# A change to a kernel

A Trainium2 kernel in raw Bass. Each change is traced through the code before it is run; then its result is given, and at the end why.

## The inputs

From the reference program:

~~~python
D_MODEL = 2048
BATCH = 1
SEQ = 512
DEPTH = 1
DEC_BATCH = 8
DEC_SEQ = 8
PAST_LEN = 4096
PAGE_SIZE = 128
MIX_WIDTH = D_MODEL
GLA_WIDTH = 3 * MIX_WIDTH // 8
ML_WIDTH = 3 * MIX_WIDTH // 8
S5_WIDTH = MIX_WIDTH - GLA_WIDTH - ML_WIDTH
GLA_HEADS = 6
GLA_DV = GLA_WIDTH // GLA_HEADS
GLA_DK = GLA_DV // 2
GLA_RANK = 16
GLA_TAU = 16.0
GLA_CHUNK = 16
ML_HEADS = 6
ML_DH = ML_WIDTH // ML_HEADS
ML_CHUNK = 64
S5_CH = 16
S5_GROUPS = S5_WIDTH // S5_CH
S5_P = 64
PEER_HEADS = 8
PEER_DQ = 256
N_KEYS = 128
N_EXPERTS = N_KEYS * N_KEYS
PEER_TOPK = 16
PEER_BLOCK = 64
NORM_EPS = 1e-6
IN_SPLITS = (GLA_HEADS * GLA_DK, GLA_HEADS * GLA_DK, GLA_WIDTH, GLA_WIDTH, GLA_RANK,
             ML_WIDTH, ML_WIDTH, ML_WIDTH, ML_WIDTH, ML_HEADS, ML_HEADS, S5_WIDTH)
IN_COLS = 2 * GLA_HEADS * GLA_DK + 2 * GLA_WIDTH + GLA_RANK + 4 * ML_WIDTH + 2 * ML_HEADS + S5_WIDTH
kernel_name = 'hymba_gla_mlstm_s5_peer_adaln_step'
~~~

The reference program's inputs, by name, type and shape:

~~~text
x_prompt: float32 [1, 512, 2048]
x_sample: float32 [8, 8, 2048]
state_gla: float32 [1, 8, 6, 64, 128]
state_mlstm_c: float32 [1, 8, 6, 128, 128]
state_mlstm_n: float32 [1, 8, 6, 128]
state_mlstm_m: float32 [1, 8, 6]
state_s5_re: float32 [1, 8, 32, 64]
state_s5_im: float32 [1, 8, 32, 64]
c_prompt: float32 [1, 2048]
c_sample: float32 [8, 2048]
w_ada: float32 [1, 2048, 12288]
b_ada: float32 [1, 12288]
norm_gain: float32 [1, 2, 2048]
w_in: float32 [1, 2048, 5916]
gla_w_gate_up: float32 [1, 16, 384]
gla_b_gate: float32 [1, 384]
gla_norm_gain: float32 [1, 768]
ml_b_igate: float32 [1, 6]
ml_b_fgate: float32 [1, 6]
ml_norm_gain: float32 [1, 768]
s5_lambda_re: float32 [1, 32, 64]
s5_lambda_im: float32 [1, 32, 64]
s5_log_dt: float32 [1, 32]
s5_b_re: float32 [1, 32, 64, 16]
s5_b_im: float32 [1, 32, 64, 16]
s5_c_re: float32 [1, 32, 16, 64]
s5_c_im: float32 [1, 32, 16, 64]
s5_d: float32 [1, 32, 16]
s5_w_glu: float32 [1, 512, 512]
s5_b_glu: float32 [1, 512]
s5_norm_gain: float32 [1, 512]
w_out: float32 [1, 2048, 2048]
peer_w_q: float32 [1, 2048, 2048]
peer_sub_keys: float32 [1, 8, 2, 128, 128]
peer_u: float32 [1, 16384, 2048]
peer_v: float32 [1, 16384, 2048]
final_gain: float32 [2048]
~~~

## The kernel

This version passes the check below. Parts that the changes do not touch are left out, as marked.

~~~python
from contextlib import ExitStack
import numpy as np
import concourse.bass as bass
from concourse import mybir
ALU = mybir.AluOpType
ACT = mybir.ActivationFunctionType
AX = mybir.AxisListType
F32 = mybir.dt.float32
F32R = mybir.dt.float32r
U32 = mybir.dt.uint32
I32 = mybir.dt.int32
P = 128
D = 2048
KC = D // P
NSEQ, SLEN = 8, 8
TP, TS = 512, NSEQ * SLEN
T = TP + TS
HALF = T // 2
NT = 5
# ... lines 20 to 26 left out
PH, NK, TOPK = 8, 128, 16
TBLK = 32
TD = 384
RND = 8
# ... lines 31 to 33 left out
WT = 256
NCOND = 1 + NSEQ
Z_GG, Z_MO, Z_SU, Z_GQ, Z_GK, Z_MQ, Z_MK, Z_N = 0, 6, 12, 16, 19, 22, 28, 34
V_NG1, V_NG2, V_FG, V_BADA, V_GG, V_MG, V_SG, V_BGLU, V_SD, V_BG, V_LRE, V_LIM, V_LDT, V_N = (
# ... lines 38 to 42 left out
class Chain:
    def __init__(self, eng, sem):
        self.eng, self.sem, self.n, self.loop = eng, sem, 0, None
# ... lines 46 to 51 left out
    def enter(self, i, per):
        self.loop, self.start, self.per = i * per, self.n, per
    def leave(self, count):
        assert self.n - self.start == self.per, (self.n - self.start, self.per)
        self.n, self.loop = self.start + self.per * count, None
def build(nc, a, o):
    ctx = ExitStack()
    with ctx:
        def sb(name, cols, dt=F32, rows=P):
            return ctx.enter_context(nc.sbuf_tensor(name, [rows, cols], dt))
        def sem(name):
            return ctx.enter_context(nc.semaphore(name))
        ident, ones, iota = sb("ident", P), sb("ones", P), sb("iota", P)
        vec = sb("vec", V_N)
        modT = sb("modT", 96 * NCOND)
        siluc = sb("siluc", KC * NCOND)
        scaleg = sb("scaleg", KC * NCOND)
# ... lines 69 to 76 left out
        rstd = sb("rstd", T)
        gate_tmp = sb("gate_tmp", TS)[:, :]
        attw = sb("attw", 4 * P + 2 * TS)
        ada_rows = sb("ada_rows", 2 * WT)
        silu32, fold9 = sb("silu32", KC * 32), sb("fold9", 16)
        AR = 46720
        arena_at = nc.sbuf_base
        arena = sb("arena", AR)
        def rounded(name, off, n):
            assert off + n <= AR
            return nc.alloc_sbuf_tensor_at(name, [P, n], F32R, offset=arena_at + 4 * off)
        def at(off, n, rows=P):
            assert off + n <= AR
            return arena[0:rows, off:off + n]
        HT, RING, ZF = 0, KC * T, KC * T + 2 * KC * WT
        MV = ZF + Z_N * T
        SM = MV + NT * 768
        GV = SM + 3 * T
        MO = ZF + Z_MO * T
# ... lines 96 to 101 stand in the diff
        sq = at(GV, 2 * T).rearrange("p (b t) -> p b t", t=T)
        gvT, mvT = (at(x, NT * 768).rearrange("p (n c) -> p n c", c=768) for x in (GV, MV))
        wsmall = at(GV + 2 * T, KC * 70).rearrange("p (c n) -> p c n", n=70)
        rows = at(SM, 3 * T).rearrange("p (r t) -> p r t", t=T)
        mixT = zF[:, 0:KC, :]
# ... lines 107 to 116 left out
        g_wgu = rstd[0:16, 0:384]
# ... lines 118 to 135 left out
        m_h = [zF[:, Z_MQ + h, :] for h in range(HEADS)]
        assert r2 + 516 + 2064 + 384 + 2048 <= RING
        def raw_head(c):
            return zF[:, Z_MQ + c - 6] if c >= 6 else zF[:, (Z_GK if c % 2 else Z_GQ) + c // 2]
        n_sq = at(0, 2 * T).rearrange("p (b t) -> p b t", t=T)
        n_rs = at(2 * T, 2 * T).rearrange("p (b t) -> p b t", t=T)
# ... lines 142 to 149 left out
        assert LATE + 10752 <= SM
# ... lines 151 to 156 left out
        s_rhos = at(MO + 2880, 72)
        s_rhosm = at(MO + 2952, 72)
        s_gl = zF[:, Z_SU:Z_SU + 4, :]
# ... lines 160 to 166 stand in the diff
        U0 = 2 * KC * T
        blk_raw = [at(U0 + 2 * D * s, D) for s in range(3)]
        blk_lo = [rounded(f"blk_lo{s}", U0 + 2 * D * s, D) for s in range(3)]
        blk_hi = [rounded(f"blk_hi{s}", U0 + 2 * D * s + D, D) for s in range(3)]
# ... lines 171 to 174 left out
        p_sc = at(C0, NT * 2 * PH * NK).rearrange("p (n c k) -> p n c k", n=NT, k=NK)
        R1 = C0 + NT * 2 * PH * NK
        p_keys = at(R1, 2 * PH * NK).rearrange("p (c n) -> p c n", n=NK)
# ... lines 178 to 196 left out
        stage = [at(C0 + s * NK * TBLK, NK * TBLK).rearrange("p (i t) -> p i t", t=TBLK) for s in range(2)]
# ... lines 198 to 213 left out
        xfin = at(10240, KC * T).rearrange("p (c t) -> p c t", t=T)
        sqf = at(26624, 2 * T).rearrange("p (b t) -> p b t", t=T)
        smp = at(28160, 4 * TS).rearrange("p (c b t) -> p c b t", c=4, t=SLEN)
        PS = ctx.enter_context(nc.psum_tensor("PS", [P, 4096], F32))
        def bank(n, lo=0, cols=512, rows_=P, base=0):
            return PS[base:base + rows_, 512 * n + lo:512 * n + lo + cols]
        def tail(pair):
            return bank(5, 192, TS) if pair == 1 else bank(1, TS * pair, TS)
        def flat(pair, cols=T):
            return PS[:, 1024 * pair:1024 * pair + cols]
        def split(pair):
            return PS[:, 1024 * pair:1024 * pair + 1024].rearrange("p (b t) -> p b t", b=2)[:, :, 0:HALF]
        def halves(ap):
            return ap.rearrange("p (b t) -> p b t", b=2)
        def seqs(ap):
            return ap.rearrange("p (b t) -> p b t", t=SLEN)
        gd = nc.dram_tensor("gate_scratch", (P, TD // TBLK, NK, TBLK), F32, kind="Internal").ap()
        ad = nc.dram_tensor("activation_scratch", (P, NK, T), F32, kind="Internal").ap()
        xd = nc.dram_tensor("x_scratch", (P, KC, T), F32, kind="Internal").ap()
        act_table = ad.rearrange("p i (t o) -> (p i t) o", o=1)
        v_table = a["peer_v"].rearrange("i p d -> (i p) d")
        cond_in, x_in, small_in = sem("cond_in"), sem("x_in"), sem("small_in")
        ring_in = [sem(f"ring{s}_in") for s in range(2)]
# ... lines 237 to 241 left out
        mod1_made = sem("mod1_made")
        ada_made, ada_out, ada_turned = sem("ada_made"), sem("ada_out"), sem("ada_turned")
        prod_made, prod_out = sem("prod_made"), sem("prod_out")
# ... lines 245 to 251 stand in the diff
                                                               sem("gla_sm"), sem("gla_att"), sem("gla_attw"))
        gla_oout, gla_kvs, gla_states = sem("gla_oout"), sem("gla_kvs"), sem("gla_states")
        ml_state_in = [sem(f"ml_state{k}_in") for k in range(2)]
# ... lines 255 to 262 left out
        hn_gate, hn_sq, hn_sum, hn_ms, hn_root, hn_out = (sem("hn_gate"), sem("hn_sq"), sem("hn_sum"), sem("hn_ms"),
                                                          sem("hn_root"), sem("hn_out"))
# ... lines 265 to 267 left out
        s5_exp, s5_dt, s5_sum = sem("s5_exp"), sem("s5_dt"), sem("s5_sum")
        gla_oatt, s5_ldt = sem("gla_oatt"), sem("s5_ldt")
        s5_bu, s5_buout, s5_h, s5_y, s5_yout = (sem("s5_bu"), sem("s5_buout"), sem("s5_h"), sem("s5_y"),
# ... lines 271 to 278 stand in the diff
        oh_made, g_made, g_out = sem("oh_made"), sem("g_made"), sem("g_out")
        g_saved = [sem(f"stage{k}_saved") for k in range(2)]
        blk_in = [sem(f"blk{k}_in") for k in range(3)]
# ... lines 282 to 286 left out
        ev_hi_made, ev_lo_made, co_made, co_hi_made, co_lo_made = (sem("ev_hi_made"), sem("ev_lo_made"), sem("co_made"),
                                                                   sem("co_hi_made"), sem("co_lo_made"))
        ev_made, vp_made, acc_made = sem("ev_made"), sem("vp_made"), sem("acc_made")
# ... lines 290 to 296 stand in the diff
        A_END = [16 * (1 + len([n for n in range(NQ, NB_ALL) if n % 3 == k])) for k in range(3)]
        def co_step(n):
            if n < RND:
# ... lines 300 to 305 left out
        TILES = ([("f", n) for n in F_TILES[0:5]] + [("v", n) for n in V_TILES[0:3]] + [("f", n) for n in F_TILES[5:14]]
# ... lines 307 to 311 left out
        Y_Z, Y_ADA, Y_OUT, Y_END = 16, 16 + len(TILES), 48 + len(TILES), 56 + len(TILES)
        def ring_fills(y):
            return 16 * (y // 2 + 1)
# ... lines 315 to 323 left out
        def _(sp):
            def spent(y):
# ... lines 326 to 329 left out
                if y < Y_OUT:
                    return ada_made, 16 + y - Y_ADA + 1
                return prod_made, 2 * (y - Y_OUT) + 2
            def load(y):
# ... lines 334 to 340 left out
                elif y < Y_OUT:
                    w = a["w_ada"][16 + y - Y_ADA]
                else:
                    w = a["w_out"][y - Y_OUT]
                sp.dma_start(ring[y % 2], w.rearrange("p (c n) -> p c n", c=KC)).then_inc(ring_in[y % 2], 16)
            sp.dma_start(siluc[:, :], a["cT"]).then_inc(cond_in, 16)
            sp.dma_start(vec[:, :], a["vecs"]).then_inc(small_in, 16)
            sp.dma_start(gbias[:, :], a["gate_bias"]).then_inc(small_in, 16)
            sp.dma_start(m0[:, :], a["m0"]).then_inc(small_in, 16)
            sp.dma_start(xT, a["xT"]).then_inc(x_in, 16)
# ... lines 351 to 353 left out
            for lo, n, dst in ((0, 16, 0), (16, 6, 32), (22, 6, 64)):
                sp.dma_start(wsmall[:, :, dst:dst + n],
# ... lines 356 to 359 left out
            for k in range(2):
                for g in range(2):
                    sp.dma_start(s_B[64 * g:64 * g + 64, k, :, 16 * g:16 * g + 16], a["s5_b"][k, g]).then_inc(s5_in, 16)
# ... lines 363 to 369 stand in the diff
                if h >= 2:
                    sp.wait_ge(ml_stored[h % 2], 64 * (h // 2))
                cs = m_Cs[:, h % 2]
                sp.dma_start(cs[:, :, 0:P], a["state_c"][:, h].rearrange("b k v -> k b v")).then_inc(ml_state_in[h % 2], 16)
                sp.dma_start(cs[:, :, P], a["state_n"][h], allow_slow_non_contiguous=True).then_inc(ml_state_in[h % 2], 16)
            def store_ml(h):
                sp.wait_ge(ml_head, h + 1)
                cs = m_Cs[:, h % 2]
                sp.dma_start(o["c_p"][h], m_C[:, 3, 0:P]).then_inc(ml_stored[h % 2], 16)
                sp.dma_start(o["n_p"][:, h:h + 1], m_C[:, 3, P:P + 1], allow_slow_non_contiguous=True).then_inc(ml_stored[h % 2], 16)
                sp.dma_start(o["c_s"][:, h].rearrange("b k v -> k b v"), cs[:, :, 0:P]).then_inc(ml_stored[h % 2], 16)
                sp.dma_start(o["n_s"][h], cs[:, :, P], allow_slow_non_contiguous=True).then_inc(ml_stored[h % 2], 16)
# ... lines 382 to 394 left out
            load(Y_OUT)
            load(Y_OUT + 1)
            for k in range(2):
                sp.wait_ge(ml_stored[k], 64 * HEADS // 2)
            sp.wait_ge(m_stored, 32)
# ... lines 400 to 413 stand in the diff
                load_block(a["w_q"][n], n, n)
            for n in range(3, NQ + 2):
                sp.wait_ge(blk_made, n - 2)
                load_block(a["w_q"][n] if n < NQ else a["peer_ut"][n - NQ], n, n % 3)
            with sp.Fori(0, (NB_ALL - NQ - 2) // 3) as i:
# ... lines 419 to 443 left out
            for k in range(3, UNITS):
                load_value(k)
                for q in range(2, NK // 4):
# ... lines 447 to 453 stand in the diff
            sp.wait_ge(y_out, 64)
        @block.gpsimd
        def _(pool):
# ... lines 457 to 459 left out
            pool.affine_select(out=ident[:, :], in_=ident[:, :], compare_op=ALU.not_equal, fill=1.0, base=0,
# ... lines 461 to 463 left out
            step(pool.tensor_tensor(fold9[:, 0:NCOND], ident[:, 0:NCOND], ident[:, 32:32 + NCOND], ALU.add))
            step(pool.tensor_tensor(fold9[:, 0:NCOND], fold9[:, 0:NCOND], ident[:, 64:64 + NCOND], ALU.add))
            step(pool.tensor_tensor(fold9[:, 0:NCOND], fold9[:, 0:NCOND], ident[:, 96:96 + NCOND], ALU.add))
            pool.iota(iota[:, :], [[1, P]], base=0, channel_multiplier=0,
# ... lines 468 to 474 left out
            def keep(ap, pattern, mult, fill=0.0, base=0):
                step(pool.affine_select(out=ap, in_=ap, compare_op=ALU.is_ge, fill=fill, base=base,
# ... lines 477 to 481 left out
            keep(seqs(scap[:, :]), [[-SLEN, NSEQ], [0, SLEN]], 1, -BIG)
# ... lines 483 to 507 left out
            for p in range(3):
                if p:
                    pool.wait_ge(gla_stored, 32 * p)
                pool.dma_start(g_S0, a["state_gla"].rearrange("b (p q) v -> p q b v", q=P)[p]).then_inc(gla_state_in, 16)
                pool.wait_ge(gla_states, p + 1)
                pool.dma_start(o["gla_p"].rearrange("(p q) v -> p q v", q=P)[p], g_S[:, 0, :]).then_inc(gla_stored, 16)
                pool.dma_start(o["gla_s"].rearrange("b (p q) v -> p q b v", q=P)[p], g_S0).then_inc(gla_stored, 16)
            pool.wait_ge(gla_stored, 96)
            pool.wait_ge(s5_stored, 32)
            for h in range(HEADS):
                cs = m_Cs[:, h % 2]
# ... lines 519 to 522 left out
                pool.tensor_copy(m_nbs, cs[:, :, P:P + 1].broadcast_to([P, NSEQ, P])).then_inc(ml_spread, 1)
                pool.wait_ge(ml_kw, h + 1)
                pool.tensor_tensor(m_kwm, m_kw[0:TS, 4:5, :].broadcast_to([TS, NSEQ, P]),
                                   segm[:, :].unsqueeze(2).broadcast_to([TS, NSEQ, P]), ALU.mult).then_inc(ml_spread, 1)
            pool.wait_ge(norm_made, 2)
            step(pool.iota(tcol[:, 0:1], [[0, 1]], base=TD, channel_multiplier=1, allow_small_or_imprecise_dtypes=True))
            for h in range(2):
                step(pool.iota(tcol[TS * h:TS * h + TS, 1:2], [[0, 1]], base=TP, channel_multiplier=1,
                               allow_small_or_imprecise_dtypes=True))
            pool.sem_inc(cols_made, 1)
            def act_column(k, s):
                dst, idx = ((act3, aidx3), (act4, aidx4))[k]
                pool.indirect_dma_start(out=dst[:, s:s + 1], out_offset=None, in_=act_table,
                                        in_offset=bass.IndirectOffsetOnAxis(ap=idx[:, s:s + 1], axis=0)
                                        ).then_inc(act_in[k], 16)
            def value_rows(s):
# ... lines 539 to 541 left out
                pool.indirect_dma_start(out=v_rows[s % ROWS], out_offset=None, in_=v_table,
                                        in_offset=bass.IndirectOffsetOnAxis(ap=idx, axis=0)
# ... lines 544 to 556 left out
        def _(act):
            step = Chain(act, act_step)
            def square_chunks(src, dst, n0):
                for c in range(KC):
# ... lines 561 to 566 stand in the diff
                        act.wait_ge(ada_made, i * 2 + (s + 1))
                        act.wait_ge(ada_turned, i * 2 + (s + 1))
                        act.activation(ada_rows[:, WT * s:WT * s + WT], bank(2 * s + 1, 0, WT),
                                       ACT.Copy).then_inc(ada_out, 1)
            def ada_tile_out(u):
                act.wait_ge(ada_made, 16 + u + 1)
                act.wait_ge(ada_turned, 16 + u + 1)
                act.activation(ada_rows[:, WT * (u % 2):WT * (u % 2) + WT], bank(3, 0, WT),
                               ACT.Copy).then_inc(ada_out, 1)
            def root(n0):
                act.wait_ge(ms_made, n0 + 1)
                act.activation(rstd[:, :], rstd[:, :], ACT.Sqrt).then_inc(root_made, 1)
# ... lines 579 to 582 left out
            act.activation(silu32[:, :].rearrange("p (c n) -> p c n", n=32)[:, :, 0:NCOND],
                           siluc[:, :].rearrange("p (c n) -> p c n", n=NCOND), ACT.Silu).then_inc(silu_made, 1)
            act.wait_ge(x_in, 16)
            square_chunks(xT, sq, 0)
# ... lines 587 to 589 left out
            act.wait_ge(small_in, 48)
            act.activation(s_par[:, 0], vec[:, V_LDT:V_LDT + 16], ACT.Exp).then_inc(s5_ldt, 1)
# ... lines 592 to 597 left out
            act.activation(rows[0:16, 0], PS[0:16, 3072:3072 + T], ACT.Copy).then_inc(small_out, 1)
            act.activation(rows[0:HEADS, 1], PS[32:32 + HEADS, 3072:3072 + T], ACT.Identity,
# ... lines 600 to 602 left out
            def s5_turned():
                for k in range(2):
                    act.wait_ge(s5_bt, k + 1)
                    act.activation(s_BT[:, k].rearrange("p q c -> p (q c)"), bank(2 + k), ACT.Copy).then_inc(s5_ready, 1)
# ... lines 607 to 621 left out
            def gla_keys():
                for n in range(NT):
                    nr = P if n < 4 else TS
                    act.wait_ge(gla_tr, n + 1)
                    act.activation(g_kd[0:nr, n, :], bank(2 + n, 0, 384, nr), ACT.Copy).then_inc(gla_ktok, 1)
            def gla_values(p):
                act.wait_ge(gla_oatt, NT * (p + 1))
                for hh, zc in ((0, Z_GQ), (1, Z_GK)):
                    step(act.activation(zF[:, zc + p, 0:TP], bank(4 + hh), ACT.Copy))
                    act.activation(zF[:, zc + p, TP:T], bank(2 + hh, 256, TS), ACT.Copy).then_inc(gla_oout, 1)
            def ml_logs():
                act.wait_ge(gla_stored, 96)
# ... lines 634 to 645 left out
            def job_out(job, u):
# ... lines 647 to 649 left out
                if kind == "f":
                    act.activation(zF[:, 2 * n + j // 2, HALF * (j % 2):HALF * (j % 2) + HALF], bank(job % 2, 0, HALF),
                                   ACT.Copy).then_inc(z_out, 1)
                else:
                    nr = P if j < 4 else TS
                    lo = WT * (n % 3)
                    act.activation((gvT if n < 3 else mvT)[0:nr, j, lo:lo + WT], bank(job % 2, 0, WT, nr),
                                   ACT.Copy).then_inc(z_out, 1)
            for u in range(len(TILES)):
                for job in range(FIRST[u], FIRST[u + 1]):
                    if job == FIRST[11]:
                        act.wait_ge(s5_yout, 20)
                    if job == FIRST[17] - 2:
                        act.wait_ge(gla_stored, 96)
# ... lines 664 to 680 left out
            for h in range(HEADS):
                act.wait_ge(ml_bc, h + 1)
                act.activation(m_E[:, 0:TP], bank(2), ACT.Copy)
                act.activation(m_E[:, TP:T], tail(1), ACT.Copy).then_inc(ml_floor, 1)
# ... lines 685 to 690 left out
            act.activation(zF[:, Z_GG:Z_GG + 6], zF[:, Z_GG:Z_GG + 6], ACT.Silu).then_inc(hn_gate, 1)
            act.activation(zF[:, Z_MO:Z_MO + 6], zF[:, Z_MO:Z_MO + 6], ACT.Sigmoid).then_inc(hn_gate, 1)
# ... lines 693 to 696 left out
            for c in range(12 + 1):
# ... lines 698 to 701 left out
                if c >= 1:
                    act.wait_ge(hn_ms, c)
                    act.activation(n_rs[:, (c - 1) % 2], n_rs[:, (c - 1) % 2], ACT.Sqrt).then_inc(hn_root, 1)
                    if c <= 8:
                        ada_tile_out(24 + c - 1)
            act.wait_ge(s5_yout, 20)
            act.activation(s_gl, s_gl, ACT.Gelu_apprx_tanh).then_inc(s5_gelu, 1)
# ... lines 709 to 718 stand in the diff
            act.wait_ge(norm_made, 2)
            act.activation(h_hi[:, :], h2T[:, :], ACT.Copy).then_inc(h_hi_made, 1)
            def high(n, k, fills):
                act.wait_ge(blk_in[k], fills)
                act.activation(blk_hi[k][:, :], blk_raw[k], ACT.Copy).then_inc(blk_hi_made, 1)
            def query_out(n, k):
                act.wait_ge(blk_made, n + 1)
                act.wait_ge(sc_made, n + 1)
                act.activation(p_qT[:, k, T:T + TS], split(k)[:, 1, HALF - TS:HALF], ACT.Copy)
                act.activation(halves(p_qT[:, k, 0:T]), split(k), ACT.Copy).then_inc(blk_out, 1)
            def gelu_out(n, k, uses):
                act.wait_ge(blk_made, n + 1)
                act.wait_ge(a_saved[k], uses)
                act.activation(halves(actv[:, k]), split(k), ACT.Gelu_apprx_tanh).then_inc(blk_out, 1)
            def save(n, k):
                act.wait_ge(blk_out, n + 4)
                act.dma_start(ad[:, n - NQ] if isinstance(n, int) else ad[:, bass.ds(n - NQ, 1), :].rearrange("p b t -> p (b t)"),
# ... lines 736 to 749 left out
            with act.Fori(0, NQ // 3) as i:
# ... lines 751 to 754 left out
            for n in range(NQ + 1, GB + 1):
# ... lines 756 to 761 left out
                if at_ == 0 and 0 <= t < 3:
                    act.wait_ge(sel_tr, t + 1)
                    act.activation(p_selT[:, :, P * t:P * t + P], bank(6, 0, 384).rearrange("p (r t) -> p r t", r=3),
                                   ACT.Copy).then_inc(sel_out, 1)
            with act.Fori(0, GL) as w:
                for u in range(16):
# ... lines 768 to 771 left out
                    act.activation(stage[k][:, :, 4 * (u % 8):4 * (u % 8) + 4].rearrange("p i t -> p t i"),
                                   bank(6 + u % 2).rearrange("p (t i) -> p t i", i=P), ACT.Copy).then_inc(g_out, 1)
# ... lines 774 to 792 left out
            def value_high(k):
# ... lines 794 to 796 left out
                act.activation(ev_hi[k % HIS][:, :], ev_raw[k % RAWS], ACT.Copy).then_inc(ev_hi_made, 1)
# ... lines 798 to 817 left out
            for c in range(KC):
                act.wait_ge(fin_made, c // 4 + 1)
                if c >= 2:
                    act.wait_ge(sq_used, 2 * KC + c - 1)
                act.activation(sqf[:, c % 2], xfin[:, c], ACT.Square).then_inc(sq_made, 1)
            root(2)
        @block.vector
        def _(dve):
            step = Chain(dve, dve_step)
            tt, ts, stt = dve.tensor_tensor, dve.tensor_scalar, dve.scalar_tensor_tensor
            mod = modT[:, :].rearrange("p (c n) -> p c n", n=NCOND)
            sc9 = scaleg[:, :].rearrange("p (c n) -> p c n", n=NCOND)
            def modulation(c0, n, at_, turns):
                dve.wait_ge(ada_turned, turns + 2)
                return tt(mod[:, c0:c0 + n], at_.rearrange("p (c n) -> p c n", n=NCOND),
                          vec[:, V_BADA + c0:V_BADA + c0 + n].unsqueeze(2).broadcast_to([P, n, NCOND]), ALU.add)
            def modulation_late(g):
                return modulation(32 + 16 * g, 16, bank(3, WT, 16 * NCOND), 16 + 8 * (g + 1))
            def inverse_root(n0, pair):
                dve.wait_ge(sq_used, KC * (n0 + 1))
                ts(rstd[:, :], flat(pair), 1.0 / D, EPS, ALU.mult, ALU.add).then_inc(ms_made, 1)
                dve.wait_ge(root_made, n0 + 1)
                step(dve.reciprocal(rstd[:, :], rstd[:, :]))
            def modulated(hT, src, gain, shift, scale):
                step(stt(sc9, mod[:, scale:scale + KC], 1.0,
                         vec[:, gain:gain + KC].unsqueeze(2).broadcast_to([P, KC, NCOND]), ALU.add, ALU.mult))
                step(tt(hT, src, rstd[:, :].unsqueeze(1).broadcast_to([P, KC, T]), ALU.mult))
                for c in range(KC):
                    ins = ts(hT[:, c, 0:TP], hT[:, c, 0:TP], sc9[:, c, 0:1], mod[:, shift + c, 0:1], ALU.mult, ALU.add)
                step(ins)
                hs = hT[:, :, TP:T].rearrange("p c (b t) -> p c b t", t=SLEN)
# ... lines 849 to 854 stand in the diff
            dve.wait_ge(small_in, 48)
            inverse_root(0, 3)
            ins = modulation(0, 32, bank(4, 0, 288), 16)
            step(ins)
            modulated(hT, xT, V_NG1, 0, 16).then_inc(norm_made, 1)
            dve.wait_ge(norm_made, 1)
            par = [s_par[:, k] for k in range(16)]
            lre, lim = vec[:, V_LRE:V_LRE + 16], vec[:, V_LIM:V_LIM + 16]
# ... lines 863 to 866 left out
            step(ts(par[11], par[11], ROUNDER, None, ALU.subtract))
            step(stt(par[12], par[11], -TWO_PI_HI, par[2], ALU.mult, ALU.add))
            step(stt(par[12], par[11], -TWO_PI_LO, par[12], ALU.mult, ALU.add))
# ... lines 870 to 872 left out
            step(tt(par[12], par[12], par[11], ALU.subtract))
# ... lines 874 to 882 left out
            step(ts(par[12], par[6], 1.0, None, ALU.subtract))
# ... lines 884 to 926 left out
            for i in range(20):
# ... lines 928 to 979 left out
                if sample:
                    step(dve.tensor_copy(s_hn[:, 0, 4 * q:4 * q + 4, :], s_h[:, 0, :, SLEN - 1:TS:SLEN]))
                    dve.tensor_copy(s_hn[:, 1, 4 * q:4 * q + 4, :], s_h[:, 1, :, SLEN - 1:TS:SLEN]).then_inc(s5_h, 1)
# ... lines 983 to 1019 left out
            for p in range(3):
                dve.wait_ge(gla_kv, p + 1)
                if p:
                    dve.wait_ge(gla_oatt, NT * p)
                    dve.wait_ge(gla_stored, 32 * p)
# ... lines 1025 to 1030 left out
                dve.wait_ge(gla_state_in, 16 * (p + 1))
                tt(g_S0m, g_S0, g_sc[:, 0, p, 16:24].unsqueeze(2).broadcast_to([P, NSEQ, P]), ALU.mult)
                dve.wait_ge(gla_ktok, NT)
                tt(g_kdm, g_kd[0:TS, 4:5, P * p:P * p + P].broadcast_to([TS, NSEQ, P]),
                   segm[:, :].unsqueeze(2).broadcast_to([TS, NSEQ, P]), ALU.mult).then_inc(gla_sm, 1)
# ... lines 1036 to 1047 left out
                tt(g_S0, g_S0, PS[:, 3072:4096].rearrange("p (n c) -> p n c", c=P), ALU.add).then_inc(gla_states, 1)
# ... lines 1049 to 1079 left out
            cols = bank(0, 0, 60).rearrange("p (k n h) -> p k n h", k=2, h=H6)
# ... lines 1081 to 1084 left out
            for h in range(HEADS):
                cs = m_Cs[:, h % 2]
# ... lines 1087 to 1107 left out
                for n in range(1, 4):
                    src = bank(7, 129 * n, 129) if n < 3 else bank(5, 0, 129)
                    step(stt(m_C[:, n], m_C[:, n - 1], m_dec[:, h, n:n + 1], src, ALU.mult, ALU.add))
                step(dve.tensor_copy(m_nb, m_C[:, 0:3, P:P + 1].broadcast_to([P, 3, P])))
# ... lines 1112 to 1119 left out
                stt(m_E[:, 0:TP], bank(2), -1.0, m_E[:, 0:TP], ALU.mult, ALU.max)
                step(stt(m_E[:, TP:T], tail(1), -1.0, m_E[:, TP:T], ALU.mult, ALU.max))
# ... lines 1122 to 1126 left out
                for b in range(NSEQ):
                    ins = stt(cs[:, b], cs[:, b], m_dec[:, h, 4 + b:5 + b], bank((4, 6, 7)[b // 3], 129 * (b % 3), 129),
                              ALU.mult, ALU.add)
                ins.then_inc(ml_head, 1)
            modulation_late(2).then_inc(mod1_made, 1)
            dve.wait_ge(hn_gate, 2)
            def head_out(c):
# ... lines 1134 to 1140 stand in the diff
                dve.wait_ge(hn_sum, c + 1)
                ts(n_rs[:, c % 2], flat(2 * (c % 2)), 1.0 / P, EPS, ALU.mult, ALU.add).then_inc(hn_ms, 1)
                if c:
# ... lines 1144 to 1146 left out
            dve.wait_ge(s5_gelu, 1)
            for m in range(4):
                dve.wait_ge(s5_sig, m + 1)
# ... lines 1150 to 1180 stand in the diff
            dve.wait_ge(h_hi_made, 1)
            tt(h_lo[:, :], h2T[:, :], h_hi[:, :].bitcast(F32), ALU.subtract).then_inc(h_lo_made, 1)
            def low(n, k):
                dve.wait_ge(blk_hi_made, n + 1)
                tt(blk_lo[k][:, :], blk_raw[k], blk_hi[k][:, :].bitcast(F32), ALU.subtract).then_inc(blk_lo_made, 1)
            def score_out(c):
                dve.wait_ge(sc_made, c + 4)
                cs = slice(c, c + 1) if isinstance(c, int) else bass.ds(c, 1)
                dve.tensor_copy(p_sc[:, 0:4, cs, :].rearrange("p n c k -> p n (c k)"),
                                bank(6).rearrange("p (n k) -> p n k", k=NK)).then_inc(sc_out, 1)
                dve.tensor_copy(p_sc[:, 4, cs, :].rearrange("p c k -> p (c k)"), bank(7, 0, NK)).then_inc(sc_out, 1)
            low(0, 0)
            low(1, 1)
            with dve.Fori(0, NQ // 3) as i:
# ... lines 1195 to 1204 left out
            dve.wait_ge(sc_out, 4 * PH + 2)
# ... lines 1206 to 1209 left out
            for n in range(NT):
                for c in range(2 * PH):
                    ins = best16(p_sv[:, c // 2, c % 2], p_siu[:, c], p_sc[:, n, c], p_rep[:, 0:NK])
# ... lines 1213 to 1225 left out
                tt(p_tv, p_tv, mx.unsqueeze(2).broadcast_to([P, PH, TOPK]), ALU.subtract).then_inc(soft_in, 1)
# ... lines 1227 to 1302 left out
            def coefficient_low(n):
                dve.wait_ge(co_hi_made, n + 1)
                tt(co_lo[n % COS][:, :], ag_acts[n // 4 % 2][:, TD * (n % 4):TD * (n % 4) + TD],
                   co_hi[n % COS][:, :].bitcast(F32), ALU.subtract).then_inc(co_lo_made, 1)
            def add_half(m):
                for c in range(RND):
# ... lines 1309 to 1312 left out
                    dst, src = acc[:, RND * (m % 2) + c], bank((c + 6) % 8, 0, TD)
                    ins = dve.tensor_copy(dst, src) if m < 2 else tt(dst, dst, src, ALU.add)
                    ins.then_inc(acc_made, 1)
            def add_rows(s):
# ... lines 1317 to 1321 left out
                dst = acc_rows[1] if s < 64 else acc_rows[0]
                dve.wait_ge(rows_in[s % ROWS], 16 * (s // ROWS + 1))
                if s in (0, 64):
                    ins = ts(dst, v_rows[s % ROWS], col, None, ALU.mult)
                else:
                    dve.wait_ge(rows_used, s)
                    ins = stt(dst, v_rows[s % ROWS], col, dst, ALU.mult, ALU.add)
# ... lines 1329 to 1336 left out
            for k in range(2, UNITS):
                value_low(k)
                for q in range(2, NK // 4):
                    if co_step(4 * q) - 2 == k:
                        coefficients(q)
                for n in range(3, NK):
                    if co_step(n) == k:
                        coefficient_low(n)
                if k % RND == 2 and k > RND:
                    add_half(k // RND - 1)
# ... lines 1347 to 1353 stand in the diff
            dve.wait_ge(acc_made, 2 * NK)
            for q in range(4):
                if q >= 2:
                    for c in range(4 * q, 4 * q + 4):
                        stt(xfin[:, c, 0:TD], acc[:, c], mod[:, 80 + c, 0:1], xfin[:, c, 0:TD], ALU.mult, ALU.add)
                dve.wait_ge(sp_turned, 4 * q + 4)
                ps = PS[:, 1024 * (q % 3):1024 * (q % 3) + 1024].rearrange("p (c t) -> p c t", c=4)
                step(tt(smp, ps[:, :, P:P + TS].rearrange("p c (b t) -> p c b t", t=SLEN),
                        mod[:, 80 + 4 * q:84 + 4 * q, 1:NCOND].unsqueeze(3).broadcast_to([P, 4, NSEQ, SLEN]), ALU.mult))
                for j in range(4):
                    c = 4 * q + j
                    stt(xfin[:, c, TD:TP], ps[:, j, 0:P], mod[:, 80 + c, 0:1], xfin[:, c, TD:TP], ALU.mult, ALU.add)
                tt(xfin[:, 4 * q:4 * q + 4, TP:T], xfin[:, 4 * q:4 * q + 4, TP:T],
                   smp.rearrange("p c b t -> p c (b t)"), ALU.add).then_inc(fin_made, 1)
                dve.wait_ge(fin_made, q + 1)
            inverse_root(2, 3)
            for c in range(KC):
                ins = stt(xfin[:, c], xfin[:, c], vec[:, V_FG + c:V_FG + c + 1], rstd[:, :], ALU.mult, ALU.mult)
                if c % 4 == 3:
                    ins.then_inc(y_made, 1)
        @block.tensor
        def _(pe):
            mm = pe.matmul
            def sum_squares(src, n0, pair):
                pe.wait_ge(consts_made, 3)
                for c in range(KC):
                    pe.wait_ge(sq_made, n0 * KC + c + 1)
                    for lo, w in ((0, TP), (TP, TS)):
                        ins = mm(flat(pair)[:, lo:lo + w], ones[:, :], src[:, c % 2, lo:lo + w],
# ... lines 1383 to 1395 left out
            def ada_tile(u):
# ... lines 1397 to 1401 left out
                if u < 32:
                    y = Y_ADA + u
                    pe.wait_ge(ring_in[y % 2], ring_fills(y))
# ... lines 1405 to 1409 left out
            with pe.Fori(0, 8) as i:
                for s in range(2):
                    pe.wait_ge(ring_in[s], i * 16 + 16)
# ... lines 1413 to 1419 left out
            for lo, w in ((0, TP), (TP, TS)):
                for c in range(KC):
                    ins = mm(PS[0:70, 3072 + lo:3072 + lo + w], wsmall[:, c, :], hT[:, c, lo:lo + w],
# ... lines 1423 to 1431 left out
            def s5_inputs(i):
# ... lines 1433 to 1436 left out
                for k in range(2):
                    for j in range(4):
                        r = slice(32 * j, 32 * j + 32)
                        ins = mm(bank(2 + j, P * k, w), s_BT[r, k, q], zF[r, Z_SU + q, lo:lo + w],
                                 start=True, stop=True)
                ins.then_inc(s5_bu, 1)
            def s5_outputs(i):
# ... lines 1444 to 1448 left out
                for j in range(4):
                    for k in range(2):
                        ins = mm(bank(6 + i % 2, 0, w, 32, 32 * j), s_CT[:, k, 4 * q + j, :], s_hs[i % 2][:, k, j, 0:w],
# ... lines 1452 to 1458 stand in the diff
                    for lo, w in ((0, TP), (TP, TS)):
                        ins = mm(flat(p + 1)[:, lo:lo + w], g_wgu[:, P * p:P * p + P], rows[0:16, 0, lo:lo + w],
# ... lines 1461 to 1482 left out
            def gla_scores(p, n):
# ... lines 1484 to 1486 left out
                for hh in range(2):
                    r = slice(GDK * hh, GDK * hh + GDK)
                    ins = mm(bank(2 + 4 * (n % 2) + hh, 0, w, w), zF[r, Z_GK + p, P * n:P * n + w], zF[r, Z_GQ + p, P * n:P * n + w],
# ... lines 1490 to 1551 left out
            for u in range(len(TILES)):
# ... lines 1553 to 1555 left out
                pe.wait_ge(ring_in[y % 2], ring_fills(y))
# ... lines 1557 to 1586 left out
            for h in range(HEADS):
# ... lines 1588 to 1621 left out
                for pair, vv, st in ((0, mvT[0:TS, 4, v], lambda b: m_Cs[:, h % 2, b, 0:P]),
# ... lines 1623 to 1625 left out
                    for b in range(NSEQ):
                        ins = mm(out[:, SLEN * b:SLEN * b + SLEN], st(b), m_qw[:, TP + SLEN * b:TP + SLEN * b + SLEN],
# ... lines 1628 to 1636 left out
            for c in range(12):
# ... lines 1638 to 1640 left out
                for lo, w in ((0, TP), (TP, TS)):
                    ins = mm(flat(2 * (c % 2))[:, lo:lo + w], ones[:, :], n_sq[:, c % 2, lo:lo + w], start=True, stop=True)
# ... lines 1643 to 1648 left out
            for m in range(4):
                for lo, w in ((0, TP), (TP, TS)):
                    for c in range(4):
                        ins = mm(flat(m)[:, lo:lo + w], s_wg[:, c, P * m:P * m + P], s_gl[:, c, lo:lo + w],
                                 start=c == 0, stop=c == 3)
                ins.then_inc(s5_glu, 1)
            pe.wait_ge(s5_sig, 5)
            for lo, w in ((0, TP), (TP, TS)):
# ... lines 1657 to 1679 stand in the diff
                hi = blk_hi[k][:, :].rearrange("p (c n) -> p c n", n=P)
                lo = blk_lo[k][:, :].rearrange("p (c n) -> p c n", n=P)
                for x in range(2):
                    cols = slice(HALF * x, HALF * x + HALF)
                    for c in range(KC):
                        mm(split(k)[:, x], hi[:, c], h_part[0][:, c, cols], start=c == 0, stop=False)
                        mm(split(k)[:, x], hi[:, c], h_part[1][:, c, cols], start=False, stop=False)
                        ins = mm(split(k)[:, x], lo[:, c], h_part[0][:, c, cols], start=False, stop=c == KC - 1)
# ... lines 1688 to 1691 left out
            def scores(c, k):
                pe.wait_ge(blk_out, c + 4)
                pe.wait_ge(sc_out, c * 2 + 2)
                keys = p_keys[:, c] if isinstance(c, int) else p_keys[:, bass.ds(c, 1), :].rearrange("p c k -> p (c k)")
                for n in range(4):
                    mm(bank(6, P * n, NK), p_qT[:, k, P * n:P * n + P], keys, start=True, stop=True)
                ins = mm(bank(7, 0, NK), p_qT[:, k, TP:T + TS], keys, start=True, stop=True)
                ins.then_inc(sc_made, 1)
            def turn_selection(n):
                pe.wait_ge(sel_made, n + 1)
                pe.wait_ge(sc_out, 4 * PH + 2)
# ... lines 1703 to 1706 left out
            with pe.Fori(0, NQ // 3) as i:
# ... lines 1708 to 1758 left out
            def turn_rows(c):
                slot = c % 12
                if c >= 12:
                    pe.wait_ge(fin_made, 1)
# ... lines 1763 to 1766 left out
            pe.wait_ge(acc_made, 2 * NK)
# ... lines 1768 to 1790 left out
    ins = {
        "cT": chunks(c.T).reshape(P, -1),
        "xT": chunks(x.T),
        "vecs": vecs(g["norm_gain"][0], g["norm_gain"][1], g["final_gain"], g["b_ada"], g["gla_norm_gain"],
                     g["ml_norm_gain"], g["s5_norm_gain"], g["s5_b_glu"], g["s5_d"], g["gla_b_gate"],
                     g["s5_lambda_re"], g["s5_lambda_im"], np.repeat(g["s5_log_dt"], S5P)),
# ... lines 1797 to 1838 left out
~~~

## The check

Each version is built for the chip and then run in the instruction-level simulator with its race detector on. The run must end, and the outputs must be finite and agree with the reference within bounds. A version can fail by a data race, a semaphore race, a deadlock, NaN or inf, wrong values, a read of memory that it has not written, or a refusal by the build. The simulator fills memory that was never written with NaN and refuses most reads of bytes that still belong to an earlier tile. The race detector takes semaphore waits and drains, with what follows from them, as order. Queue order serves between TensorE's matmuls and transposes, except in the row-tile case below; on another engine it does not order a compute instruction's write after an earlier compute instruction's read, whatever the distance. It also counts as data races, when nothing orders them, two engines on one PSUM bank and 32-partition quadrant, reads included; two matmuls from different row tiles of one tiling mode into one bank and quadrant; and two Pool instructions in which different Q7 cores both read or both write the same 16 partitions, the cores being counted from each operand's start partition. A wait on an engine's compute instruction covers its earlier compute instructions. Most reads of SBUF or PSUM bytes last written under another tensor's name are refused, padding included.

## Change 1, to the kernel above

~~~diff
--- before.py
+++ after.py
@@ -96,6 +96,7 @@
         LATE = ZF + Z_MQ * T
         LAST = ZF + (Z_N - 1) * T
         hT = at(HT, KC * T).rearrange("p (c t) -> p c t", t=T)
+        ring_flat = [at(RING + s * KC * WT, KC * WT) for s in range(2)]
         ring = [at(RING + s * KC * WT, KC * WT).rearrange("p (c n) -> p c n", c=KC) for s in range(2)]
         zF = at(ZF, Z_N * T).rearrange("p (c t) -> p c t", t=T)
         xT = at(ZF, KC * T).rearrange("p (c t) -> p c t", t=T)
@@ -160,7 +161,13 @@
         s_wg = at(ZF + (Z_GQ + 4) * T, 4 * 512).rearrange("p (c n) -> p c n", c=4)
         s_sg = at(ZF + (Z_GQ + 8) * T, 4 * T).rearrange("p (c t) -> p c t", t=T)
         xres = at(ZF + KC * T, KC * T).rearrange("p (c t) -> p c t", t=T)
-        sq2 = at(ZF, 2 * T).rearrange("p (b t) -> p b t", t=T)
+        sq2 = at(ZF + 32 * T, 2 * T).rearrange("p (b t) -> p b t", t=T)
+        mix_hi, mix_lo = rounded("mix_hi", HT, KC * T), rounded("mix_lo", ZF, KC * T)
+        mix_raw = nc.alloc_sbuf_tensor_at("mix_raw", [P, KC * T], F32, offset=arena_at + 4 * ZF)[:, :].rearrange(
+            "p (c t) -> p c t", t=T)
+        mix_part = [t[:, :].rearrange("p (c t) -> p c t", t=T) for t in (mix_hi, mix_lo)]
+        out_hi = [rounded(f"out_hi{s}", x, KC * WT) for s, x in enumerate((ZF + 32 * T, SM + 2 * T))]
+        out_lo = [rounded(f"out_lo{s}", RING + s * KC * WT, KC * WT) for s in range(2)]
         h2T = nc.alloc_sbuf_tensor_at("h2T", [P, KC * T], F32, offset=arena_at)
         h_hi, h_lo = rounded("h_hi", KC * T, KC * T), rounded("h_lo", 0, KC * T)
         h_part = [t[:, :].rearrange("p (c t) -> p c t", t=T) for t in (h_hi, h_lo)]
@@ -245,7 +252,7 @@
         wsmall_clear, wsmall_in, small_made, small_out = (sem("wsmall_clear"), sem("wsmall_in"), sem("small_made"),
                                                           sem("small_out"))
         z_made, z_out = sem("z_made"), sem("z_out")
-        gla_w_in, gla_state_in, gla_stored = sem("gla_w_in"), sem("gla_state_in"), sem("gla_stored")
+        gla_state_in, gla_stored = sem("gla_state_in"), sem("gla_stored")
         gla_lin, gla_ln, gla_dist, gla_exp, gla_kdec = (sem("gla_lin"), sem("gla_ln"), sem("gla_dist"),
                                                         sem("gla_exp"), sem("gla_kdec"))
         gla_tr, gla_ktok, gla_kv, gla_sm, gla_att, gla_attw = (sem("gla_tr"), sem("gla_ktok"), sem("gla_kv"),
@@ -271,8 +278,10 @@
                                                 sem("s5_yout"))
         s5_gelu, s5_glu, s5_sig, s5_mix, s5_stored = (sem("s5_gelu"), sem("s5_glu"), sem("s5_sig"), sem("s5_mix"),
                                                       sem("s5_stored"))
-        x_again, res_made, x_saved = sem("x_again"), sem("res_made"), sem("x_saved")
-        keys_in, sc_made, sc_out = sem("keys_in"), sem("sc_made"), sem("sc_out")
+        res_made, x_saved = sem("res_made"), sem("x_saved")
+        mix_hi_made, mix_lo_made, out_hi_made, out_lo_made = (sem("mix_hi_made"), sem("mix_lo_made"),
+                                                              sem("out_hi_made"), sem("out_lo_made"))
+        sc_made, sc_out = sem("sc_made"), sem("sc_out")
         h_hi_made, h_lo_made = sem("h_hi_made"), sem("h_lo_made")
         soft_in, soft_out = sem("soft_in"), sem("soft_out")
         sel_made, sel_tr, sel_out = sem("sel_made"), sem("sel_tr"), sem("sel_out")
@@ -290,7 +299,7 @@
         cols_made, idx_made, act_in = sem("cols_made"), sem("idx_made"), [sem(f"act{k}_in") for k in range(2)]
         rows_in = [sem(f"rows{k}_in") for k in range(ROWS)]
         rows_used, sp_turned = sem("rows_used"), sem("sp_turned")
-        x_back, fin_made, y_made, y_out = sem("x_back"), sem("fin_made"), sem("y_made"), sem("y_out")
+        fin_made, y_made, y_out = sem("fin_made"), sem("y_made"), sem("y_out")
         NQ, NB_ALL = KC, KC + NK
         TB = 9
         GB, GL = NQ + 2 + TB * NT, TD // (2 * TBLK)
@@ -363,7 +372,7 @@
                     sp.dma_start(s_CT[64 * g:64 * g + 64, k, :, 16 * g:16 * g + 16], a["s5_c"][k, g]).then_inc(s5_in, 16)
             sp.wait_ge(norm_made, 1)
             sp.dma_start(s_h0, a["s5_h0"]).then_inc(s5_in, 16)
-            sp.dma_start(g_wgu, a["w_gate_up"]).then_inc(gla_w_in, 16)
+            sp.dma_start(g_wgu, a["w_gate_up"]).then_inc(small_in, 16)
             for y in range(Y_Z + 2, Y_ADA + 2):
                 load(y)
             def load_ml(h):
@@ -400,14 +409,14 @@
             sp.wait_ge(hn_out, 12)
             sp.dma_start(s_wg, a["w_glu"].rearrange("p (c n) -> p c n", c=4)).then_inc(s5_in, 16)
             sp.wait_ge(s5_mix, 3)
-            sp.dma_start(xres, a["xT"]).then_inc(x_again, 16)
+            sp.dma_start(xres, a["xT"]).then_inc(x_in, 16)
             for y in range(Y_OUT + 2, Y_END):
                 load(y)
             sp.wait_ge(res_made, KC)
             sp.dma_start(xd, xres).then_inc(x_saved, 16)
             sp.wait_ge(x_saved, 16)
             sp.wait_ge(norm_made, 2)
-            sp.dma_start(p_keys, a["keysT"].rearrange("p (c n) -> p c n", n=NK)).then_inc(keys_in, 16)
+            sp.dma_start(p_keys, a["keysT"].rearrange("p (c n) -> p c n", n=NK)).then_inc(small_in, 16)
             def load_block(src, n, k):
                 sp.dma_start(blk_raw[k], src).then_inc(blk_in[k], 16)
             for n in range(3):
@@ -447,7 +456,7 @@
                     if co_step(4 * q - 5) + 4 == k:
                         load_factors(q)
             sp.wait_ge(rows_used, NSP)
-            sp.dma_start(xfin, xd).then_inc(x_back, 16)
+            sp.dma_start(xfin, xd).then_inc(x_in, 16)
             for q in range(4):
                 sp.wait_ge(y_made, q + 1)
                 sp.dma_start(o["yT"][:, 4 * q:4 * q + 4], xfin[:, 4 * q:4 * q + 4]).then_inc(y_out, 16)
@@ -561,6 +570,9 @@
                     if c >= 2:
                         act.wait_ge(sq_used, n0 * KC + c - 1)
                     act.activation(dst[:, c % 2], src[:, c], ACT.Square).then_inc(sq_made, 1)
+            def mix_high(cs):
+                for c in cs:
+                    act.activation(mix_part[0][:, c], mix_raw[:, c], ACT.Copy).then_inc(mix_hi_made, 1)
             def ada_first_out():
                 with act.Fori(0, 8) as i:
                     for s in range(2):
@@ -709,10 +721,25 @@
             for m in range(4):
                 act.wait_ge(s5_glu, m + 1)
                 act.activation(s_sg[:, m], flat(m), ACT.Sigmoid, bias=vec[:, V_BGLU + m:V_BGLU + m + 1]).then_inc(s5_sig, 1)
+                act.wait_ge(hn_out, 3 * m + 3)
+                mix_high(range(3 * m, 3 * m + 3))
             act.wait_ge(s5_mix, 1)
             act.activation(s_gl, s_sg, ACT.Square).then_inc(s5_sig, 1)
             act.wait_ge(s5_mix, 2)
             act.activation(rstd[:, :], rstd[:, :], ACT.Sqrt).then_inc(s5_sig, 1)
+            def out_high(t):
+                act.wait_ge(ring_in[(Y_OUT + t) % 2], ring_fills(Y_OUT + t))
+                if t >= 2:
+                    act.wait_ge(prod_made, 2 * (t - 2) + 2)
+                for q in range(4):
+                    cols = slice(1024 * q, 1024 * q + 1024)
+                    act.activation(out_hi[t % 2][:, cols], ring_flat[t % 2][:, cols], ACT.Copy).then_inc(out_hi_made, 1)
+            out_high(0)
+            out_high(1)
+            act.wait_ge(s5_mix, 3)
+            mix_high(range(12, 16))
+            for t in range(2, 8):
+                out_high(t)
             act.wait_ge(res_made, KC)
             square_chunks(xres, sq2, 1)
             root(1)
@@ -849,6 +876,16 @@
                 wide = [P, KC, NSEQ, SLEN]
                 step(tt(hs, hs, sc9[:, :, 1:NCOND].unsqueeze(3).broadcast_to(wide), ALU.mult))
                 return tt(hs, hs, mod[:, shift:shift + KC, 1:NCOND].unsqueeze(3).broadcast_to(wide), ALU.add)
+            def mix_low(cs, n):
+                for k, c in enumerate(cs):
+                    dve.wait_ge(mix_hi_made, n + k + 1)
+                    tt(mix_part[1][:, c], mix_raw[:, c], mix_part[0][:, c].bitcast(F32), ALU.subtract).then_inc(mix_lo_made, 1)
+            def out_low(t):
+                for q in range(4):
+                    dve.wait_ge(out_hi_made, 4 * t + q + 1)
+                    cols = slice(1024 * q, 1024 * q + 1024)
+                    tt(out_lo[t % 2][:, cols], ring_flat[t % 2][:, cols], out_hi[t % 2][:, cols].bitcast(F32),
+                       ALU.subtract).then_inc(out_lo_made, 1)
             for places, n in ((prod_out, 4), (sc_out, 2)):
                 dve.sem_inc(places, n)
             dve.wait_ge(x_in, 16)
@@ -1134,7 +1171,7 @@
                 dve.wait_ge(hn_root, c + 1)
                 step(dve.reciprocal(n_rs[:, c % 2], n_rs[:, c % 2]))
                 step(stt(n_rs[:, c % 2], raw_head(c), vec[:, V_GG + c:V_GG + c + 1], n_rs[:, c % 2], ALU.mult, ALU.mult))
-                ins = tt(zF[:, c], n_rs[:, c % 2], zF[:, c], ALU.mult)
+                ins = tt(mix_raw[:, c], n_rs[:, c % 2], zF[:, c], ALU.mult)
                 ins.then_inc(hn_out, 1)
                 dve.wait_ge(hn_out, c + 1)
             for c in range(12):
@@ -1150,31 +1187,38 @@
                 ins = tt(s_sg[:, m], s_sg[:, m], s_gl[:, m], ALU.mult)
                 if m < 3:
                     step(ins)
+                    mix_low(range(3 * m, 3 * m + 3), 3 * m)
             ins.then_inc(s5_mix, 1)
+            mix_low(range(9, 12), 9)
             dve.wait_ge(s5_sum, 1)
             ts(rstd[:, :], flat(0), 1.0 / 512, EPS, ALU.mult, ALU.add).then_inc(s5_mix, 1)
             dve.wait_ge(s5_sig, 6)
             step(dve.reciprocal(rstd[:, :], rstd[:, :]))
             for m in range(4):
-                ins = stt(zF[:, Z_SU + m], s_sg[:, m], vec[:, V_SG + m:V_SG + m + 1], rstd[:, :], ALU.mult, ALU.mult)
+                ins = stt(mix_raw[:, Z_SU + m], s_sg[:, m], vec[:, V_SG + m:V_SG + m + 1], rstd[:, :], ALU.mult, ALU.mult)
                 if m < 3:
                     step(ins)
             ins.then_inc(s5_mix, 1)
-            dve.wait_ge(x_again, 16)
-            def residual(i, base, m, dst, chunk, gate_chunk):
-                xc = dst[:, bass.ds(chunk, 1), :].rearrange("p c t -> p (c t)")
-                gcol = modT[:, bass.ds((chunk + gate_chunk) * NCOND, NCOND)]
-                dve.wait_ge(prod_made, chunk + (base + 1))
-                step(tt(seqs(gate_tmp), seqs(flat(m)[:, TP:T]), gcol[:, 1:NCOND].unsqueeze(2).broadcast_to([P, NSEQ, SLEN]),
+            out_low(0)
+            mix_low(range(12, 16), 12)
+            out_low(1)
+            dve.wait_ge(x_in, 32)
+            def residual(chunk):
+                m = chunk % 2
+                xc, gcol = xres[:, chunk], mod[:, 32 + chunk]
+                pair = PS[:, 1024 * m:1024 * m + 1024].rearrange("p (b t) -> p b t", b=2)
+                dve.wait_ge(prod_made, chunk + 1)
+                step(tt(seqs(gate_tmp), seqs(pair[:, 1, 256:T - 256]), gcol[:, 1:NCOND].unsqueeze(2).broadcast_to([P, NSEQ, SLEN]),
                         ALU.mult))
-                stt(xc[:, 0:TP], flat(m)[:, 0:TP], gcol[:, 0:1], xc[:, 0:TP], ALU.mult, ALU.add).then_inc(prod_out, 1)
+                stt(halves(xc[:, 0:TP]), pair[:, :, 0:256], gcol[:, 0:1], halves(xc[:, 0:TP]), ALU.mult, ALU.add
+                    ).then_inc(prod_out, 1)
                 tt(xc[:, TP:T], xc[:, TP:T], gate_tmp, ALU.add).then_inc(res_made, 1)
                 dve.wait_ge(res_made, chunk + 1)
-            with dve.Fori(0, 8) as i:
-                step.enter(i, 2)
-                for m in range(2):
-                    residual(i, 0, m, xres, i * 2 + m, 32)
-            step.leave(8)
+            for t in range(8):
+                residual(2 * t)
+                residual(2 * t + 1)
+                if t < 6:
+                    out_low(t + 2)
             dve.wait_ge(prod_out, 16 + 4)
             inverse_root(1, 3)
             modulated(h2T[:, :].rearrange("p (c t) -> p c t", t=T), xres, V_NG2, 48, 64).then_inc(norm_made, 1)
@@ -1347,7 +1391,7 @@
                 while placed < NSP and rows_step(placed) == k:
                     add_rows(placed)
                     placed += 1
-            dve.wait_ge(x_back, 16)
+            dve.wait_ge(x_in, 48)
             for c in range(RND):
                 stt(xfin[:, c, 0:TD], acc[:, c], mod[:, 80 + c, 0:1], xfin[:, c, 0:TD], ALU.mult, ALU.add)
             add_half(2 * NK // RND - 1)
@@ -1452,7 +1496,7 @@
                                  start=k == 0, stop=k == 1)
                 ins.then_inc(s5_y, 1)
             def gla_gates():
-                pe.wait_ge(gla_w_in, 16)
+                pe.wait_ge(small_in, 64)
                 pe.wait_ge(masks_made, 1)
                 pe.wait_ge(s5_yout, 20)
                 for p in range(3):
@@ -1657,23 +1701,26 @@
                 for c in range(4):
                     ins = mm(flat(0)[:, lo:lo + w], ones[:, :], s_gl[:, c, lo:lo + w], start=c == 0, stop=c == 3)
             ins.then_inc(s5_sum, 1)
-            pe.wait_ge(s5_mix, 3)
-            pe.wait_ge(hn_out, 12)
+            pe.wait_ge(mix_lo_made, 16)
             with pe.Fori(0, 4) as i:
                 for x in range(2):
                     y = Y_OUT + x
-                    pe.wait_ge(ring_in[y % 2], i * 16 + ring_fills(y))
+                    pe.wait_ge(out_lo_made, i * 8 + (4 * x + 4))
+                    hi, lo = (t[x][:, :].rearrange("p (c n) -> p c n", c=KC) for t in (out_hi, out_lo))
                     for m in range(2):
                         pe.wait_ge(prod_out, i * 4 + (2 * x + m + 3))
-                        for lo, w in ((0, TP), (TP, TS)):
+                        for b in range(2):
+                            out, cols = bank(2 * m + b, 0, (256, T - 256)[b]), slice(256 * b, (256, T)[b])
                             for c in range(KC):
-                                ins = mm(flat(m)[:, lo:lo + w], ring[y % 2][:, c, P * m:P * m + P], mixT[:, c, lo:lo + w],
-                                         start=c == 0, stop=c == KC - 1)
+                                wc = slice(P * m, P * m + P)
+                                mm(out, hi[:, c, wc], mix_part[0][:, c, cols], start=c == 0, stop=False)
+                                mm(out, hi[:, c, wc], mix_part[1][:, c, cols], start=False, stop=False)
+                                ins = mm(out, lo[:, c, wc], mix_part[0][:, c, cols], start=False, stop=c == KC - 1)
                         ins.then_inc(prod_made, 1)
             sum_squares(sq2, 1, 3)
             pe.wait_ge(h_hi_made, 1)
             pe.wait_ge(h_lo_made, 1)
-            pe.wait_ge(keys_in, 16)
+            pe.wait_ge(small_in, 80)
             def block_product(n, k, between=None):
                 pe.wait_ge(blk_lo_made, n + 1)
                 pe.wait_ge(blk_out, n + 1)
~~~

### Trace

**Step 1. Inventory, in diff order.**
- `ring_flat`: flat arena views of the two ring slots.
- `sq2` moves to ZF+32T. New `mix_hi`, `mix_lo`, `mix_raw`, `out_hi[2]`, `out_lo[2]`, fixed over the arena.
- Semaphores `gla_w_in`, `x_again`, `keys_in`, `x_back` are dropped and their increments go to `small_in` and `x_in`. `mix_hi_made`, `mix_lo_made`, `out_hi_made`, `out_lo_made` are added.
- SP: g_wgu and keys now count on `small_in`; xres and xfin count on `x_in`.
- ACT: `mix_high` and `out_high` split mix chunks and w_out tiles.
- DVE: `mix_low` and `out_low`; head and S5 outputs go to `mix_raw`; `residual` is unrolled over banks 2m and 2m+1.
- PE: three rounded matmuls per chunk, waiting on `mix_lo_made` and `out_lo_made`; waits on `small_in` 64 and 80.

**Step 2. Addresses, in fp32 words.** T=576 and KC·T=9216. RING=9216, slots 9216..13312 and 13312..17408. ZF=17408, MV=36992, SM=40832, GV=42560, AR=46720. `mix_hi` is 0..9216, `mix_lo` and `mix_raw` 17408..26624, xres 26624..35840, `out_hi0` 35840..39936, `out_hi1` 41984..46080. Every end is inside AR, and `out_hi0` clears xres.

**Step 3. Does `mix_hi` overwrite live n_sq/n_rs (words 0..2304)?** ACT writes chunk 0 after `s5_glu` 1. PE issues the GLU matmuls after its 12 head sums, so n_sq has been read. `s_wg` is loaded only after `sp.wait_ge(hn_out, 12)`, which also follows the `ml_stored` and `m_stored` waits. PE's wait for that load is in lines left out (1643 to 1648). The printed `hn_out` 3 alone would not protect n_rs, since later heads still use it; the protection rests on waits that are left out. No finding is taken from this.

**Step 4. Names for the mix.** `mix_raw` chunks 0..11 are written by `head_out` and 12..15 by the final stt. ACT and DVE read them as `mix_raw`. DVE then writes `mix_lo` on the same bytes, element for element, after `mix_hi_made` n+k+1. The mix_low calls wait for 1..3, 4..6, 7..9, 10..12 and 13..16, matching ACT's order. PE waits for `mix_lo_made` 16. Closed.

**Step 5. Merged semaphores.** `small_in` reaches 48 from three loads. g_wgu is issued after `norm_made` 1, which follows DVE's `wait_ge(small_in, 48)`, so 64 means all four. Keys follow `norm_made` 2 and give 80. `x_in` gets 16, then 32 after `s5_mix` 3, then 48 after `rows_used`. The counts are ordered.

**Step 6. Which ring slot holds w_out tile t?** SP writes `ring[y % 2]` and increments `ring_in[y % 2]`, with y=Y_OUT+t. ACT waits on `ring_in[(Y_OUT + t) % 2]` but reads `ring_flat[t % 2]`. The two agree only if Y_OUT is even.
- Y_OUT is `48 + len(TILES)`.
- An "f" tile n fills `zF[:, 2 * n + j // 2]`. Z_N=34 chunks make 17 tiles.
- A "v" tile n fills 256 columns at `WT * (n % 3)` of gvT for n<3 and of mvT otherwise. Each is 768 wide, so there are 6 tiles.
- The printed slices 5+3+9=17 leave 3 "f" and 3 "v" tiles, for 23 in all. The end of the list is left out, but these consumers fix its contents.

So Y_ADA=39, Y_OUT=71 and Y_END=79. Y_OUT is odd.

**Step 7. First trips with Y_OUT=71.** Tile 0 is y=71: slot 1, `ring_in[1]`, with `ring_fills(71)`=16·36=576. Tile 1 is y=72: slot 0, `ring_in[0]`, with `ring_fills(72)`=592.
- `out_high(0)`: ACT waits for `ring_in[1]` ≥ 576, then reads `ring_flat[0]`, words 9216..13312. These are the bytes that load y=72 writes, and that load signals `ring_in[0]`.
- Does another wait order load 72 before this read? SP issues `load(Y_OUT)` and `load(Y_OUT + 1)`, then waits for `ml_stored`, `m_stored`, `hn_out` and `s5_mix`, none of them signalled by load 72. The s_wg DMA comes later from the same engine, but the Trainium skill's DMA page says DMAs through the same engine or queue are not ordered and that only the full completion semaphore is. The first consumer wait for 592 on `ring_in[0]` is in `out_high(1)`, after this read. DVE's `out_low(0)` waits only for `out_hi_made`, and it writes `out_lo[0]` over the same slot.

The ACT read and the DVE write of slot 0 are therefore unordered with load 72's write. This holds even if the load finished long before.

**Step 8. Later trips.** `out_high(1)` waits for `ring_in[0]` and reads slot 1, which is tile 0. The first two tiles are swapped, so PE would produce output columns in the wrong chunks. SP issues load y=73 into slot 1 once `prod_made` reaches 2, while PE may still read `out_lo[1]` for its second tile: another race. `out_high(2)` waits for `ring_in[1]` and `prod_made` 2, then reads slot 0, where y=74 is held until `prod_made` 4; those bytes still carry the `out_lo0` name. At t=7 the same crossing remains: y=78 is in slot 0 and the read is of slot 1.

**Step 9. PE and residual.** PE takes `out_hi[x]` and `out_lo[x]` with `out_lo_made` at 8i+4 and 8i+8, consistent with its producer. The outputs are 256 and 320 columns in banks 2m and 2m+1, one bank each. `prod_out` starts at 4 and the waits are 4i+3..4i+6, so each pair is drained before reuse. The residual reads 256+256 and then 64 columns at 256..320 of the second bank, matching 512+64. All matmul operands are F32R tensors.

**Step 10. Waiting cycle?** DVE raises `s5_mix` to 3 before `out_low(0)`. ACT runs out_high 0 and 1, then mix_high 12..15. DVE asks for out_hi 4, mix_hi 16, then out_hi 8. `out_high(t)` waits for `prod_made` 2t-2, from products of tiles already lowered. No cycle forms. `sq2` over `out_hi0` is written after `res_made` 16, which follows the last product.

**Step 11. Weighing.** The slot parity fault is met first, at `out_high(0)`: the wait is on one slot's semaphore and the access on the other slot. It holds on every schedule, ahead of the stale-name read at t=2 and of the swapped values. The forecast is a data race on ring slot 0 between load y=72 and the ACT read, or the DVE overwrite of the same bytes.

Verdict before the run: it fails with a data race (chance of passing: 5 in 100).

### Result

The version failed with a data race.

~~~text
RaceCondition: Single-core race (core 0)
WRITE(arena) without proper synchronization with prior op READ(out_lo1_55) which is PE instruction #3894, but this WRITE is only synchronized with PE instructions through #3891. The current op is SDMA packets on HWDGE queue of SP (qSPDynamicHW) engines 0,1,2,3,4,5,6,7,8,9,10,11,12,13,14,15 (#131 on engine 0).
Prior Instruction I-15193 :  PE Matmult out=[dt.float32@PS_set:[[4096, 128], [1, 256]]] in=[dt.float32r@mix_hi_49_set:[[9216, 128], [1, 256]], dt.float32r@out_lo1_55_set:[[4096, 128], [1, 128]]] start_tensor_calc=False stop_tensor_calc=False tile_size=(128, 128) tile_position=(0, 0) 
Current Instruction I-321 :  SP DMACopy wait:S[prod_made]>=2 out=[dt.float32@arena_set+13312:[[46720, 128], [1, 4096]]] in=[dt.float32@in_w_out_set+1048576:[[4096, 128], [1, 4096]]] queue=qSPDynamicHW mode=Copy oob_is_err=True cce_op=AluOpType.bypass single_packet=False ant_dge_precooked=True  update:S[ring1_in]+=16
~~~

## Trying a fix

Step 8 found this race, from step 6's odd Y_OUT: the SP write at arena+13312 is load y=73 into slot 1, released by prod_made>=2, while PE #3894 reads out_lo1 for tile 1. Raw and low views need the slot (Y_OUT + t) % 2.

~~~diff
--- before.py
+++ after.py
@@ -734,5 +734,5 @@
                 for q in range(4):
                     cols = slice(1024 * q, 1024 * q + 1024)
-                    act.activation(out_hi[t % 2][:, cols], ring_flat[t % 2][:, cols], ACT.Copy).then_inc(out_hi_made, 1)
+                    act.activation(out_hi[t % 2][:, cols], ring_flat[(Y_OUT + t) % 2][:, cols], ACT.Copy).then_inc(out_hi_made, 1)
             out_high(0)
             out_high(1)
@@ -885,5 +885,6 @@
                     dve.wait_ge(out_hi_made, 4 * t + q + 1)
                     cols = slice(1024 * q, 1024 * q + 1024)
-                    tt(out_lo[t % 2][:, cols], ring_flat[t % 2][:, cols], out_hi[t % 2][:, cols].bitcast(F32),
+                    slot = (Y_OUT + t) % 2
+                    tt(out_lo[slot][:, cols], ring_flat[slot][:, cols], out_hi[t % 2][:, cols].bitcast(F32),
                        ALU.subtract).then_inc(out_lo_made, 1)
             for places, n in ((prod_out, 4), (sc_out, 2)):
@@ -1707,5 +1708,5 @@
                     y = Y_OUT + x
                     pe.wait_ge(out_lo_made, i * 8 + (4 * x + 4))
-                    hi, lo = (t[x][:, :].rearrange("p (c n) -> p c n", c=KC) for t in (out_hi, out_lo))
+                    hi, lo = (t[:, :].rearrange("p (c n) -> p c n", c=KC) for t in (out_hi[x], out_lo[y % 2]))
                     for m in range(2):
                         pe.wait_ge(prod_out, i * 4 + (2 * x + m + 3))
~~~

ACT now reads the slot whose ring_in it awaited, DVE lowers that tile in place, and PE reads the same slot. Thus prod_made 2 ends the last read of slot 1 before load y=73. Counts and space stay unchanged, and the high copies keep tile parity. The remaining risk is a hidden fault, chiefly the new views over arena bytes whose earlier users, or the waits for them, stand in left-out lines, such as mix_hi over n_rs; it seems moderate. Chance of passing: 83 in 100.

The patched version passed the check.

The pass confirms that indexing the raw and low views by the loader's slot closes the race; the three hunks were run only together, and the patched version was not run on a chip. The patch cures the fault: it adds no wait and gives up no overlap and no part of the change. Swapping the two offsets in `ring_flat` and `out_lo` would be another place, but it would fix the odd parity in the layout.

## Why change 1 failed

The deciding rule, that a write needs an order by waits or drains, with what follows from them, after another engine's earlier read, is in the message and the stated check; the slot arithmetic comes from the code. Before the change PE waited on, and read, `ring[y % 2]` of one `y`, so `prod_made` released the slot just read. A chip would be harmed too (not run): weights still in use could be overwritten, and tiles 0 and 1 would be swapped in any case.

The trace in hindsight. Step 6 decided it, though its Y_OUT=71 rested on left-out tile lines; the message's slot for tile 2 confirms only the odd parity. Step 8 named the reported pair. Step 7 is false in "therefore unordered with load 72's write", and step 11 in "is met first, at `out_high(0)`" and in its forecast of a race on slot 0 with load 72: the run reported a read by PE, which comes after that ACT read. Likely s_wg's completion ordered load 72, since the Trainium skill's DMA page makes the increment land only after every earlier write of that SDMA engine; PE's wait for it is left out. The stale name, the swap and the t=7 crossing of step 8 are absent from the patched version.

To carry over. When new stages index a double buffer by a local tile number while the loader uses a global one, compute the parity of the offset and check that every reader, alias and release count names the slot actually being refilled.
